# A change to a kernel

A Trainium2 kernel in raw Bass. Each change is traced through the code before it is run; then its result is given, and at the end why.

## The inputs

From the reference program:

~~~python
D_MODEL = 1024
BATCH = 1
SEQ = 2048
DEPTH = 1
CTX_LEN = 256
GRID_W = 64
CONV_WIDTH = 512
HGRN_WIDTH = 512
MIX_WIDTH = CONV_WIDTH + HGRN_WIDTH
HGRN_HEAD_DIM = 128
HGRN_HEADS = HGRN_WIDTH // HGRN_HEAD_DIM
CONV_K = 31
CONV_PAD = (CONV_K - 1) // 2
CHUNK = 64
N_EXPERTS = 16
EXPERT_FF = D_MODEL
CAPACITY_FACTOR = 2
N_MOD = 6
EPS = 1e-6
OFF_CONV_A = 0
OFF_CONV_B = OFF_CONV_A + CONV_WIDTH
OFF_Q = OFF_CONV_B + CONV_WIDTH
OFF_I = OFF_Q + HGRN_WIDTH
OFF_FF = OFF_I + HGRN_WIDTH
OFF_FB = OFF_FF + HGRN_WIDTH
OFF_G = OFF_FB + HGRN_WIDTH
IN_COLS = OFF_G + HGRN_WIDTH
kernel_name = 'hymba_conformer_hgrn2_ecmoe_dit'
_drawn_inputs = setup_inputs
def setup_inputs(seed: int = 0) -> dict:
    key = jax.random.key(seed)
    ks = jax.random.split(key, 21)
    f32 = jnp.float32
    def nrm(k, shape, scale):
        return jax.random.normal(k, shape, f32) * scale
    return {
        'x': nrm(ks[0], (BATCH, SEQ, D_MODEL), 1.0),
        'c': nrm(ks[1], (BATCH, D_MODEL), 1.0),
        'ctx': nrm(ks[2], (BATCH, CTX_LEN, D_MODEL), 1.0),
        'c_ctx': nrm(ks[3], (D_MODEL,), 1.0),
        'ada_w': nrm(ks[4], (DEPTH, D_MODEL, N_MOD * D_MODEL), D_MODEL ** -0.5),
        'ada_b': nrm(ks[5], (DEPTH, N_MOD * D_MODEL), 0.02),
        'norm1_g': 1.0 + nrm(ks[6], (DEPTH, D_MODEL), 0.02),
        'w_in': nrm(ks[7], (DEPTH, D_MODEL, IN_COLS), D_MODEL ** -0.5),
        'conv_taps': nrm(ks[8], (DEPTH, CONV_K, CONV_WIDTH), CONV_K ** -0.5),
        'conv_bias': nrm(ks[9], (DEPTH, CONV_WIDTH), 0.02),
        'conv_ln_g': 1.0 + nrm(ks[10], (DEPTH, CONV_WIDTH), 0.02),
        'conv_ln_b': nrm(ks[11], (DEPTH, CONV_WIDTH), 0.02),
        'hgrn_lb_logits': nrm(ks[12], (DEPTH + 1, 2, HGRN_WIDTH), 0.5),
        'hgrn_norm_g': 1.0 + nrm(ks[13], (DEPTH, HGRN_WIDTH), 0.02),
        'w_out': nrm(ks[14], (DEPTH, MIX_WIDTH, D_MODEL), MIX_WIDTH ** -0.5),
        'norm2_g': 1.0 + nrm(ks[15], (DEPTH, D_MODEL), 0.02),
        'router_w': nrm(ks[16], (DEPTH, D_MODEL, N_EXPERTS), D_MODEL ** -0.5),
        'w_gate': nrm(ks[17], (DEPTH, N_EXPERTS, D_MODEL, EXPERT_FF), D_MODEL ** -0.5),
        'w_up': nrm(ks[18], (DEPTH, N_EXPERTS, D_MODEL, EXPERT_FF), D_MODEL ** -0.5),
        'w_down': nrm(ks[19], (DEPTH, N_EXPERTS, EXPERT_FF, D_MODEL), EXPERT_FF ** -0.5),
        'final_g': 1.0 + nrm(ks[20], (D_MODEL,), 0.02),
    }
def setup_inputs(seed=0):
    import zlib
    import numpy as np
    out = dict(_drawn_inputs(seed))
    spreads = {}
    factors = {'ctx': 6.908,
     'c_ctx': 5.569,
     'norm1_g': 2.703,
     'conv_bias': 16.882,
     'conv_ln_g': 34.736,
     'conv_ln_b': 38.463,
     'hgrn_norm_g': 13.742,
     'final_g': 8.747,
     'norm2_g': 8.0}
    for name, (base, spread) in spreads.items():
        noise = np.random.default_rng([zlib.crc32(name.encode()), seed]).standard_normal(out[name].shape)
        drawn = base * np.exp(spread * noise) if base else spread * noise
        out[name] = __import__('jax').numpy.asarray(drawn.astype(out[name].dtype))
    for name, factor in factors.items():
        out[name] = (out[name] * factor).astype(out[name].dtype)
    return out
~~~

## The kernel

This version passes the check below. Parts that the changes do not touch are left out, as marked.

~~~python
from contextlib import ExitStack
import concourse.bass as bass
from concourse import mybir
F32 = mybir.dt.float32
BF16 = mybir.dt.bfloat16
I32 = mybir.dt.int32
U32 = mybir.dt.uint32
ACT = mybir.ActivationFunctionType
ALU = mybir.AluOpType
AX = mybir.AxisListType
P = 128
D = 1024
KD = D // P
# ... lines 14 to 16 left out
SEG = 512
# ... lines 18 to 25 left out
CH = 32
# ... lines 27 to 32 left out
class Mem:
    def __init__(self, nc, ctx, side=None):
        self.nc, self.ctx, self.side = nc, ctx, side
    def sb(self, name, shape, dt=F32):
        return self.ctx.enter_context(self.nc.sbuf_tensor(name, shape, dt, side=self.side))
    def ps(self, name, shape, dt=F32):
        return self.ctx.enter_context(self.nc.psum_tensor(name, shape, dt))
    def sem(self, name):
        return self.nc.alloc_semaphore(name)
# ... lines 42 to 57 left out
def modulate_stage(nc, K, I, scr, CW_):
    NCH = 4
    LATER = (4, 5)
    groups = [(0, 2)] + [(2 + 4 * s, 4) for s in range(NSEG)]
    NQ = len(groups) * KD
    with nc.cleanup_on_exit(), ExitStack() as ctx:
# ... lines 64 to 66 left out
        cmix = m.sb("cmix", [P, KD, CH])
        gsel = m.sb("gsel", [P, 2])
        big = m.sb("big", [P, NCH, KD, SEG])
        xc = CW_.first[:].rearrange("p a s k n -> p (a s k n)").bitcast(F32).rearrange("p (n d) -> p n d", d=D)
        xg1 = m.sb("xg1", [P, 4, D])
        modrow = m.sb("modrow", [P, 2 * D])
        adab = modrow[0:1].rearrange("p (n e) -> p n e", e=SEG)
        modc = m.sb("modc", [P, 2 * KD, 2])
        n1c = m.sb("n1c", [P, KD])
        A1 = m.sb("A1", [P, KD, 2])
        junk = m.sb("junk", [P, D], BF16)
        ss = m.sb("ss", [P, 5, 4])
        rstd = m.sb("rstd", [P, 5, 4])
        hf = m.sb("hf", [P, 4, SEG])
        pm = K["pab"]
        pt = [K["pout"][i // 2][:, i % 2] for i in range(4)]
        csil = m.sb("csil", [P, 2, KD])
        adab2 = m.sb("adab2", [1, 2, SEG])
        c_in, col_in, adab_in, ada_in, x_in = (m.sem("c_in"), m.sem("col_in"), m.sem("adab_in"), m.sems("ada_in", NCH + 2),
# ... lines 86 to 91 stand in the diff
        ada_v = I["ada_w"][0].rearrange("(p k) e -> p k e", k=KD)
        def rows_of(g):
            if g < 2:
                return (xc, xg1[:])[g]
            return big[:, g - 2].rearrange("p k e -> p (k e)").rearrange("p (n d) -> p n d", d=D)
        def later(n):
            if n == 4:
                return big[:, 3]
            return xg1[:].rearrange("p n d -> p (n d)").rearrange("p (k e) -> p k e", e=SEG)
        def on_dve(q):
            return q % 2 == 1
        def wait_lo(engine, q):
# ... lines 104 to 107 left out
        def lo(engine, q):
            g, k = divmod(q, KD)
            t0, n = groups[g]
# ... lines 111 to 113 left out
        with nc.Block() as block:
            @block.sync
            def _(sp):
                def load_rows(g):
                    t0, n = groups[g]
                    src = I["ctx"][0] if g == 0 else I["x"][0, (t0 - 2) * P:(t0 - 2 + n) * P, :]
                    if g >= 2:
                        sp.wait_ge(mod_ps, g - 1)
# ... lines 122 to 126 left out
                for g in range(2, len(groups)):
                    load_rows(g)
                    if g < 4:
                        CW_.load(sp, g - 2)
                for n in LATER:
                    if n == 4:
                        sp.wait_ge(mod_ps, NCH)
                    else:
                        sp.wait_ge(tp_ps, 2 * KD)
                    sp.dma_start(later(n), ada_v[:, :, n * SEG:(n + 1) * SEG]).then_inc(ada_in[n], 16)
                for s in range(2, 4):
# ... lines 138 to 144 stand in the diff
                with nc.allow_non_contiguous_dma(reason="1024 single norm weights into columns"):
                    pool.dma_start(n1c[:], I["norm1_g"][0].rearrange("(k p) -> p k", p=P)).then_inc(col_in, 16)
                for q in range(NQ):
                    if not on_dve(q):
                        pool.wait_ge(hi_ok, q + 1)
                        lo(nc.gpsimd, q)
                    if q in (KD + 4, KD + 6):
                        w = (q - KD - 4) // 2
                        pool.wait_ge(CW_.hi_ok, w + 1)
                        CW_.low(nc.gpsimd, w, CW_.first[:, 0, w], CW_.first[:, 1, w])
            @block.scalar
            def _(act):
# ... lines 157 to 159 left out
                act.dma_start(adab2[:], I["ada_b"][:, 4 * SEG:6 * SEG].rearrange("a (n e) -> a n e", e=SEG)).then_inc(adab_in, 16)
                act.wait_ge(c_in, 32)
                nc.scalar.activation(cth[:], cc[:], ACT.Tanh, scale=0.5).then_inc(c_th, 1)
                def square(g, j):
                    t0, n = groups[g]
# ... lines 165 to 170 left out
                    if j == n - 1:
                        act.wait_ge(ss_ok, t0 + n)
                        act.wait_ge(K["const_ok"], K["n_const"])
                        nc.scalar.activation(ss[:, g, 0:n], ss[:, g, 0:n], ACT.Sqrt, bias=K["eps"][:, 0:1],
                                             scale=1.0 / D).then_inc(std_ok, 1)
                for g in range(2):
                    for j in range(groups[g][1]):
                        square(g, j)
                act.wait_ge(a1_ok, 1)
                for g, (t0, n) in enumerate(groups):
                    s = 0 if g else 1
                    for k in range(KD):
                        q = g * KD + k
                        act.wait_ge(tp_ps, q + 1)
                        if q >= 4:
                            wait_lo(act, q - 4)
                        nc.scalar.activation(hf[:, q % 4, 0:n * P], pt[q % 4][:, 0:n * P], ACT.Identity,
                                             bias=modc[:, k, s:s + 1], scale=A1[:, k, s:s + 1]).then_inc(hf_ok, 1)
                        if g == 0 and k >= KD - 4:
                            square(2, k - (KD - 4))
                        if k >= KD - 4 and 1 <= g < len(groups) - 2:
                            square(g + 2, k - (KD - 4))
                        if g == 1 and k in (2, 4):
# ... lines 194 to 199 stand in the diff
                nc.vector.scalar_tensor_tensor(csil[:], cth[:], 1.0, cc[:], ALU.add, ALU.mult).then_inc(c_sil, 1)
                dve.wait_ge(c_sil, 1)
                nc.vector.tensor_scalar(K["sil"][:], csil[:, 0, :], 0.5, None, ALU.mult).then_inc(c_mix, 1)
                for s in range(2):
                    nc.vector.tensor_scalar(cmix[:, :, 16 * s:16 * s + 16],
                                            csil[:, s, :].unsqueeze(2).broadcast_to([P, KD, 16]), 0.5, None,
                                            ALU.mult).then_inc(c_mix, 1)
                dve.wait_ge(K["const_ok"], K["n_const"])
                nc.vector.tensor_reduce(gsel[:], K["ident"][:].rearrange("p (g s e) -> p s e g", g=4, s=2)[:, :, 0, :], AX.X, ALU.add)\
                    .then_inc(c_mix, 1)
                def mod_out(n):
                    dve.wait_ge(mod_ps, n + 1)
                    nc.vector.tensor_copy(modrow[:, n * SEG:(n + 1) * SEG], pm[n][:]).then_inc(mod_sb, 1)
                def inverse(g):
                    n = groups[g][1]
# ... lines 215 to 217 left out
                def normed(g, j):
                    row = rows_of(g)[:, j, :]
                    nc.vector.tensor_scalar(row, row, rstd[:, g, j:j + 1], None, ALU.mult).then_inc(xn_ok, 1)
# ... lines 221 to 224 left out
                for g in range(2):
                    inverse(g)
                    for j in range(groups[g][1]):
# ... lines 228 to 238 left out
                dve.wait_ge(a1_ok, 1)
                for g, (t0, n) in enumerate(groups):
                    s = 0 if g else 1
                    for k in range(KD):
                        q = g * KD + k
                        dve.wait_ge(hf_ok, q + 1)
                        nc.vector.tensor_copy(K["hhi"][:, k, t0 * P:(t0 + n) * P], hf[:, q % 4, 0:n * P]).then_inc(hi_ok, 1)
                        if on_dve(q):
                            dve.wait_ge(hi_ok, q + 1)
                            lo(nc.vector, q)
                        if k < 4 and 1 <= g < len(groups) - 1:
# ... lines 250 to 260 stand in the diff
                pe.wait_ge(c_mix, 4)
                pe.wait_ge(adab_in, 32)
                for n in range(NCH):
                    nc.tensor.matmul(pm[n][0:CH], K["ones"][0:1, 0:CH], adab[0:1, n, :], start=True, stop=False,
                                     skip_group_check=True)
                def column_groups(n):
                    pe.wait_ge(ada_in[n], 16)
                    for k in range(KD):
                        j = k % 4
                        last = nc.tensor.matmul(pm[n][j * CH:(j + 1) * CH], cmix[:, k, :], big[:, n, k, :],
                                                start=(0 < k < 4), stop=(k >= 4), skip_group_check=True)
                    last.then_inc(mod_ps, 1)
                def columns(q):
                    pe.wait_ge(mod_sb, q + 1)
                    for a in range(4):
                        j = 4 * q + a
                        last = nc.tensor.matmul(pt[q][:, 2 * a:2 * a + 2], modrow[:, j * P:(j + 1) * P], gsel[:], start=True,
                                                stop=True, skip_group_check=True)
                    last.then_inc(modc_ps, 1)
                def first_product(n, mm):
                    ab, r = divmod(mm, 3 * KD)
                    k, part = divmod(r, 3)
                    if r == 0:
                        pe.wait_ge(CW_.lo_ok, 2)
                        pe.wait_ge(hi_ok, (n + 2) * KD)
                        pe.wait_ge(lod_ok, (n + 2) * KD // 2)
                        pe.wait_ge(lop_ok, (n + 2) * KD // 2)
                        pe.wait_ge(mod_sb, ab + 1 if n == 0 else 5 + ab)
                    t0 = TC + n * SEG
                    w = CW_.first[:, part // 2, ab, k, :]
                    x = K["hlo" if part == 1 else "hhi"][:, k, t0:t0 + SEG]
                    ins = nc.tensor.matmul(K["pab"][2 * n + ab][:], w, x, start=(r == 0), stop=(r == 3 * KD - 1))
                    if mm == 6 * KD - 1:
                        ins.then_inc(CW_.ab_ps, 1)
# ... lines 295 to 300 left out
                for g, (t0, n) in enumerate(groups):
                    tiles += n
                    pe.wait_ge(xn_ok, tiles)
                    for k in range(KD):
                        q = g * KD + k
                        if q >= 4:
                            pe.wait_ge(hf_ok, q - 3)
                        else:
                            pe.wait_ge(modc_sb, q + 1)
                        for j in range(n):
                            last = nc.tensor.transpose(pt[q % 4][:, j * P:(j + 1) * P],
                                                       rows_of(g)[:, j, k * P:(k + 1) * P], K["ident"][:])
                        last.then_inc(tp_ps, 1)
# ... lines 314 to 329 stand in the diff
                for mm in range(3 * KD, 6 * KD):
                    first_product(1, mm)
class ConvWeights:
    SLAB = [(COL_A, 0), (COL_B, 1), (COL_A + P, 2), (COL_B + P, 3)]
    SLAB += [(COL_I + h * P, 4 + h) for h in range(HEADS)]
    SLAB += [(COL_A + 2 * P, 0), (COL_B + 2 * P, 1), (COL_A + 3 * P, 2), (COL_B + 3 * P, 3)]
    SLAB += [(COL_Q + h * P, h) for h in range(HEADS)] + [(COL_G + h * P, 4 + h) for h in range(HEADS)]
# ... lines 337 to 344 stand in the diff
    def low(self, engine, s, hi, out):
        engine.tensor_tensor(out, self.st[:, s % 4], hi, ALU.subtract).then_inc(self.lo_ok, 1)
    def load(self, sp, s):
        col = self.SLAB[s][0]
        sp.dma_start(self.st[:, s % 4], self.src[:, :, col:col + P]).then_inc(self.loaded[s % 4], 16)
class GateWeights:
    def __init__(self, m, I, st):
        self.src = I["w_in"][0].rearrange("(k p) n -> p k n", p=P)
        self.st = st[:, 0:2]
        self.hi = st[:, 2].rearrange("p k n -> p (k n)").bitcast(BF16).rearrange("p (d k n) -> p d k n", d=2, k=KD)
        self.lo = st[:, 3].rearrange("p k n -> p (k n)").bitcast(BF16).rearrange("p (d k n) -> p d k n", d=2, k=KD)
        self.loaded, self.hi_ok, self.lo_ok = m.sems("hw_in", 2), m.sem("hw_hi"), m.sem("hw_lo")
# ... lines 357 to 365 left out
def conv_stage(nc, K, I, scr, CW_, GW_):
    SLAB = CW_.SLAB
# ... lines 368 to 375 left out
        if n >= 1:
            KIND.insert(first + 1, ("mod", n - 1))
        LN_JOBS.append(range(first, first + WITH_LN + (n >= 1)))
    KIND.insert(-1, ("mod", NSEG - 1))
    REST = range(LN_JOBS[-1][-1] + 1, len(KIND))
    JOBS = len(KIND)
    MOD_JOB = [j for j in range(JOBS) if KIND[j][0] == "mod"]
    NB = 3
    EH = SEG // 2
    with nc.cleanup_on_exit(), ExitStack() as ctx:
        m = Mem(nc, ctx)
        wst = CW_.st
# ... lines 388 to 394 stand in the diff
        cb = m.sb("cb", [P, NCT])
        lg = m.sb("lg", [P, 2, NCT])
        sq = m.sb("sq", [P, NCT, SEG])
        rs = m.sb("rs", [P, SEG])
        y = m.sb("y", [P, 2, SEG])
        tl = m.sb("tl", [P, 2, SEG])
        mh = m.sb("mh", [P, 2, SEG], BF16)
        ml = m.sb("ml", [P, 2, SEG], BF16)
        ada = u[:].rearrange("p a t -> p (a t)").rearrange("p (s k e) -> p s k e", s=2, k=KD)
        msum = m.sb("msum", [P, SEG])
        adab = m.sb("adab", [NSEG, SEG])
        pa, pb = K["pab"][0::2], K["pab"][1::2]
        pmu, pva = pa, pb
        pjob = [K["pout"][i // 2][:, i % 2] for i in range(4)]
        job_ps, job_ok, job_out = m.sem("job_ps"), m.sem("job_ok"), m.sems("job_out", NB)
        gt_ok, gj_ok = m.sem("cgt_ok"), m.sem("cgj_ok")
        late_out = m.sems("late_out", NB)
# ... lines 412 to 418 stand in the diff
        y_ok, yh_ok, t_ok, o_ok, mh_ok, ml_ok = (m.sem("y_ok"), m.sem("yh_ok"), m.sem("t_ok"), m.sem("o_ok"),
                                                 m.sem("mh_ok"), m.sem("ml_ok"))
        m_out = m.sems("m_out", 2)
        ada_v = I["ada_w"][0].rearrange("(p k) e -> p k e", k=KD)
        LATE = range(JOBS - 3, JOBS)
        def high(w):
            return CW_.first[:, 0, w] if w < 2 else whi[:, w - 2]
        def low(w):
            return CW_.first[:, 1, w] if w < 2 else wlo[:, w - 2]
        def gates(j):
            return sum(KIND[i][0] == "g" for i in range(j + 1))
# ... lines 430 to 434 left out
        def to_store(j):
            what, r = KIND[j]
            if what == "v":
                return scr["v"][:, :, r, :].rearrange("h p d -> p h d"), jb[:, j % NB].rearrange("p (h d) -> p h d", h=HEADS)
            if what == "mod":
                return scr["modrows"][2 + r:3 + r, :], jb[0:1, j % NB]
            return scr[what][r // NSEG, :, r % NSEG * SEG:(r % NSEG + 1) * SEG], jb[:, j % NB]
        with nc.Block() as block:
            @block.sync
            def _(sp):
                for s in range(4, len(SLAB)):
                    sp.wait_ge(w_lo, s - 3)
                    CW_.load(sp, s)
# ... lines 448 to 450 left out
                sp.wait_ge(tap_ok, NCT * TAPS)
# ... lines 452 to 456 left out
                for n in range(NSEG):
                    for c in range(NCT):
# ... lines 459 to 464 left out
                        for part, buf in ((0, mh), (1, ml)):
                            dst = scr["mixed"][4 * n:4 * n + 4, :, part, c, :]
# ... lines 467 to 497 left out
            def _(act):
                def w_split(s):
                    act.wait_ge(w_in[s % 4], 16 * (s // 4 + 1))
                    if 8 <= s < 12:
                        act.wait_ge(ab_ps, NSEG * ((s - 8) // 2 + 1))
                    elif 12 <= s < 16:
                        act.wait_ge(ab_ps, NSEG * NCT)
                    elif s >= 16:
                        act.wait_ge(job_ps, JV)
                    CW_.high(nc, s, high(SLAB[s][1]))
                def job(j):
                    act.wait_ge(job_ps, j + 1)
                    if j >= NB:
                        act.wait_ge(job_out[j % NB], 16 * (j // NB))
                    if KIND[j][0] == "g":
                        nc.scalar.activation(jb[:, j % NB], pjob[j % 4], ACT.Tanh, scale=0.5).then_inc(gt_ok, 1)
                        return
                    rows = slice(0, 1) if KIND[j][0] == "mod" else slice(0, P)
                    nc.scalar.activation(jb[rows, j % NB], pjob[j % 4][rows], ACT.Copy).then_inc(job_ok, 1)
                for c in range(NCT):
                    for n in range(NSEG):
                        q = c * NSEG + n
# ... lines 520 to 526 stand in the diff
                        else:
                            job(q - NSEG)
                    if c < 2:
                        w_split(8 + 2 * c)
                        w_split(9 + 2 * c)
                for j in range(WITH_U, WITH_U + WITH_TAPS):
                    job(j)
                    for s in {WITH_U: (12, 13, 14, 15), JV: (16, 17, 18, 19)}.get(j, ()):
                        w_split(s)
                def squares(n):
                    for c in range(NCT):
                        act.wait_ge(xc_ok, n * NCT + c + 1)
# ... lines 539 to 541 left out
                nc.scalar.activation(GW_.lbd[:], GW_.lbd[:], ACT.Tanh, scale=0.5).then_inc(GW_.lb_ok, 1)
                squares(0)
                for n in range(NSEG):
# ... lines 545 to 550 left out
                    nc.scalar.activation(rs[:], rs[:], ACT.Exp, scale=-0.5).then_inc(rs_ok, 1)
# ... lines 552 to 564 left out
                    for c in range(NCT):
# ... lines 566 to 570 left out
                        nc.scalar.activation(y[:, q % 2], sl, ACT.Identity, bias=lg[:, 1, c:c + 1],
                                             scale=lg[:, 0, c:c + 1]).then_inc(yh_ok, 1)
                        act.wait_ge(yh_ok, q + 1)
                        nc.scalar.activation(tl[:, q % 2], y[:, q % 2], ACT.Tanh).then_inc(t_ok, 1)
# ... lines 575 to 584 left out
            def _(dve):
                def w_split(s):
                    dve.wait_ge(w_hi, s + 1)
                    w = SLAB[s][1]
                    CW_.low(nc.vector, s, high(w), low(w))
                def gated(c, n):
                    q = c * NSEG + n
                    dve.wait_ge(b_th, q + 1)
                    nc.vector.scalar_tensor_tensor(u[:, c % 2, n * SEG:(n + 1) * SEG], th[:, q % 2], 1.0, pa[q % 2][:],
                                                   ALU.add, ALU.mult).then_inc(u_ok, 1)
# ... lines 595 to 607 left out
                for c in range(NCT):
                    dve.wait_ge(u_ok, NSEG * (c + 1))
                    dve.wait_ge(par_ok, 2)
                    acc, up = co[:, c, :], u[:, c % 2, :]
                    nc.vector.tensor_scalar(acc, up, taps[:, c, PAD:PAD + 1], cb[:, c:c + 1], ALU.mult, ALU.add)\
                        .then_inc(tap_ok, 1)
                    steps += 1
                    a3, u3 = acc.rearrange("p (r w) -> p r w", w=GW), up.rearrange("p (r w) -> p r w", w=GW)
                    for k in range(TAPS):
# ... lines 617 to 625 left out
                        dve.wait_ge(tap_ok, steps)
                        nc.vector.scalar_tensor_tensor(o, i, taps[:, c, k:k + 1], o, ALU.mult, ALU.add).then_inc(tap_ok, 1)
# ... lines 628 to 638 left out
                dve.wait_ge(tap_ok, steps)
                def channel_sum(n):
# ... lines 641 to 643 left out
                    nc.vector.tensor_tensor(th[:], x[:, 0:2], x[:, 2:4], ALU.add).then_inc(sx_ok, 1)
                    dve.wait_ge(sx_ok, 2 * n + 1)
                    nc.vector.tensor_tensor(th[:, 0], th[:, 0], th[:, 1], ALU.add).then_inc(sx_ok, 1)
# ... lines 647 to 656 left out
                def modulation(e):
# ... lines 658 to 662 left out
                    nc.vector.tensor_scalar(out, ada[:, h, 0, :], K["sil"][:, 0:1], None, ALU.mult).then_inc(ada_ok, 1)
                    for k in range(1, KD):
                        dve.wait_ge(ada_ok, e * KD + k)
                        nc.vector.scalar_tensor_tensor(out, ada[:, h, k, :], K["sil"][:, k:k + 1], out, ALU.mult, ALU.add)\
# ... lines 667 to 722 left out
            def _(pe):
                def job(j):
# ... lines 725 to 733 left out
                    elif what == "mod":
                        pe.wait_ge(adab_in, 16)
                        pe.wait_ge(ada_ok, 2 * KD * (r + 1))
                        nc.tensor.matmul(bank[0:1, :], K["ones"][:, 0:1], msum[:], start=True, stop=False)
# ... lines 738 to 746 left out
                for c in range(NCT):
                    pe.wait_ge(w_lo, (2, 4, 10, 12)[c])
                    for n in range(2 if c == 0 else 0, NSEG):
                        q = c * NSEG + n
                        if q >= 2:
                            pe.wait_ge(u_ok, q - 1)
                        t0 = TC + n * SEG
                        for s, bank in ((2 * c % 4, pa), (2 * c % 4 + 1, pb)):
# ... lines 755 to 757 left out
                        last.then_inc(ab_ps, 1)
# ... lines 759 to 762 left out
                def mean(n):
# ... lines 764 to 766 left out
                    nc.tensor.matmul(pmu[n % 2][:], K["mean_cw"][:], th[:, 0], start=True, stop=True).then_inc(mu_ps, 1)
# ... lines 768 to 785 left out
def heads_stage(nc, K, I, scr, GW_):
# ... lines 787 to 789 left out
    BLK = P // CH
# ... lines 791 to 835 left out
    with nc.cleanup_on_exit(), ExitStack() as ctx:
# ... lines 837 to 869 left out
        pm = m.ps("hpm", [P, SEG])
# ... lines 871 to 891 left out
        lpm = [pm[:], pj[1], po[0][:], po[1][:]]
# ... lines 893 to 898 left out
        def diagonal(p, n, j0=0, count=BLK):
            base = KX[:, p, j0 * (P + CH):j0 * (P + CH) + 1]
            return bass.AP(base.tensor, base.offset, [list(base.ap[0]), [BLK * P, n], [P + CH, count], [1, CH]])
        def towards(p, n, i, j0, count):
            return KX[:, p].rearrange("p (t i s) -> p t i s", i=BLK, s=P)[:, 0:n, i, j0 * CH:(j0 + count) * CH]\
                .rearrange("p t (b j) -> p t b j", j=CH)
# ... lines 905 to 917 left out
        with nc.Block() as block:
            @block.sync
            def _(sp):
# ... lines 921 to 924 left out
                def load(h):
                    wait(sp, u_ps, U(h, 2 - NU))
                    hv = scr["v"][bass.ds(h, 1)].rearrange("h p t d -> p (h t) d")
                    hq = scr["q"][bass.ds(h, 1)].rearrange("h p t -> p (h t)")
# ... lines 929 to 940 left out
                def store(r, js):
                    for j in js:
                        wait(sp, hml_ok, r * NSEG + j + 1)
                        for part, buf in ((1, ml), (0, mh)):
                            n = READ[j]
                            dst = scr["mixed"][4 * n:4 * n + 4, :, part, bass.ds(r + NCT, 1), :]
# ... lines 947 to 949 left out
                def one(h, prev, cur, nxt):
# ... lines 951 to 954 left out
                    if cur:
                        wait(sp, hm_ok, h * NSEG)
                        sp.dma_start(gT[:], scr["g"][bass.ds(h, 1)].rearrange("h p t -> p (h t)")).then_inc(g_in, 16)
# ... lines 958 to 967 left out
                for t in range(2):
                    sp.dma_start(K["out_mx"][t][:, :, 0:KD - 1], scr["mixed"][t, :, :, 0:KD - 1, :]).then_inc(mx_in, 16)
                wait(sp, mx_in, 32)
            @block.gpsimd
            def _(pool):
# ... lines 973 to 982 left out
                def decay_k(h, i):
                    h, i = at(h, i)
                    p, n, nt = i % 2, size(i), tiles(i)
                    b4 = lambda t: t[:, p, 0:n].rearrange("p (t b j) -> p t b j", b=BLK, j=CH)
# ... lines 987 to 992 left out
                    nc.gpsimd.tensor_tensor(b4(KK), diagonal(p, nt), se[:, p, 0:nt, 4:8].unsqueeze(3)
                                            .broadcast_to([P, nt, BLK, CH]), ALU.mult).then_inc(kd_ok, 1)
                    if UNITS[i][1] >= 0:
                        for to, j0, count, c in cross(p):
                            nc.gpsimd.tensor_tensor(towards(p, nt, to, j0, count), diagonal(p, nt, j0, count),
                                                    se[:, p, 0:nt, c:c + count].unsqueeze(3)
                                                    .broadcast_to([P, nt, count, CH]), ALU.mult).then_inc(kx_ok, 1)
# ... lines 1000 to 1019 left out
            def _(act):
# ... lines 1021 to 1024 left out
                def gate(h, i):
# ... lines 1026 to 1031 left out
                    nc.scalar.activation(g, pj[p][:, 0:n], ACT.Relu, bias=capz[:, 0:1], scale=-1.0).then_inc(th_ok, 1)
                    wait(act, th_ok, U(h, i) + 1)
                    nc.scalar.activation(g, g, ACT.Exp, bias=capz[:, 0:1], scale=-1.0).then_inc(ez_ok, 1)
                    wait(act, ez_ok, U(h, i) + 1)
                    nc.scalar.activation(g, g, ACT.Ln, bias=1.0).then_inc(sp_ok, 1)
                def logs(h, i):
# ... lines 1038 to 1042 left out
                    nc.scalar.activation(KK[:, p, 0:n], KK[:, p, 0:n], ACT.Exp, bias=lh[:, d, 0:1], scale=-1.0).then_inc(kk_ok, 1)
# ... lines 1044 to 1046 left out
                    nc.scalar.activation(E[:, p, 0:n], KK[:, p, 0:n], ACT.Ln, bias=1.0, scale=-1.0).then_inc(lf_ok, 1)
                def exps(h, i):
# ... lines 1049 to 1055 left out
                    nc.scalar.activation(B[:, p, 0:n], B[:, p, 0:n], ACT.Exp, scale=-1.0).then_inc(eb_ok, 1)
# ... lines 1057 to 1074 left out
                def mean_log(r, j):
# ... lines 1076 to 1078 left out
                    nc.scalar.activation(rsb[:, j % 2], pm[:], ACT.Ln, bias=K["eps"][:, 0:1]).then_inc(ln_ok, 1)
                def inverse_root(r, j):
                    wait(act, ln_ok, r * NSEG + j + 1)
                    nc.scalar.activation(rsb[:, j % 2], rsb[:, j % 2], ACT.Exp, scale=-0.5).then_inc(rs_ok, 1)
# ... lines 1083 to 1133 left out
                def last_inverse_root(j):
                    wait(act, ln_ok, LAST * NSEG + j + 1)
                    nc.scalar.activation(lrs[j], lrs[j], ACT.Exp, scale=-0.5).then_inc(rs_ok, 1)
# ... lines 1137 to 1148 left out
            def _(dve):
# ... lines 1150 to 1157 left out
                def sums(h, i):
                    h, i = at(h, i)
                    p, n, nt, d = i % 2, size(i), tiles(i), UNITS[i][0]
                    mid, end = (CH // 2 - 1, P - 1) if d == 0 else (CH // 2, 0)
# ... lines 1162 to 1166 left out
                    b4 = B[:, p, 0:n].rearrange("p (t b j) -> p t b j", b=BLK, j=CH)
# ... lines 1168 to 1174 left out
                    nc.vector.tensor_tensor(b4, b4, s3[:, :, 0:4].unsqueeze(3).broadcast_to([P, nt, BLK, CH]),
# ... lines 1176 to 1193 left out
                def decay_q_start(h, i):
# ... lines 1195 to 1201 left out
                    b4 = lambda t: t[:, p].rearrange("p (t b j) -> p t b j", b=BLK, j=CH)
                    nc.vector.tensor_tensor(b4(QI), b4(E), se[:, p, :, 0:4].unsqueeze(3).broadcast_to([P, ST, BLK, CH]),
# ... lines 1204 to 1338 left out
            def _(pe):
                def project(h, i, mm):
                    h, i = at(h, i)
                    d, n, t0 = UNITS[i][0], size(i), tok0(i)
                    k = mm // 3
                    if mm == 0:
                        wait(pe, w_lo, h * 2 + d + 1)
                        wait(pe, th_ok, U(h, i - 1))
                    w = (whi, whi, wlo)[mm % 3][:, d, k, :]
                    x = K[("hhi", "hlo", "hhi")[mm % 3]][:, k, t0:t0 + n]
                    ins = nc.tensor.matmul(pj[i % 2][:, 0:n], w, x, start=(mm == 0), stop=(mm == 3 * KD - 1))
                    if mm == 3 * KD - 1:
# ... lines 1351 to 1359 left out
                def score(h, i, n):
# ... lines 1361 to 1368 left out
                    keys = max((n % BLK + 1) * CH, KEYS_MIN) if p == 0 else P
                    ins = nc.tensor.matmul(pat[0:keys, n * CH:(n + 1) * CH], KX[:, p, n * P:n * P + keys],
                                           E[:, p, n * CH:(n + 1) * CH], start=True, stop=True)
# ... lines 1372 to 1388 left out
                def output(h, i, mm):
# ... lines 1390 to 1394 left out
                    if mm == (0 if second else ST):
# ... lines 1396 to 1400 left out
                    if mm < ST:
                        if second:
                            nc.tensor.matmul(po[p][:, mm * P:(mm + 1) * P], v[:, v0 + mm, :],
                                             AT[:, seg_of(i), mm * P:(mm + 1) * P], start=(mm == 0), stop=False,
                                             skip_group_check=True)
                    else:
                        n = mm - ST
                        t = order(i)[n]
                        _, b, k = start(i, n)
                        ins = nc.tensor.matmul(po[p][:, t * P:(t + 1) * P], S[:, d, b, k, :], QI[:, p, t * P:(t + 1) * P],
                                               start=(n == 0 and not second), stop=(n == ST - 1), skip_group_check=True)
                        if n == ST - 1:
                            ins.then_inc(o_ps, 1)
                def mean(r, j):
                    wait(pe, osq_ok, r * NSEG + j + 1)
                    wait(pe, ln_ok, r * NSEG + j)
                    nc.tensor.matmul(pm[:], K["mean_p"][:], sqb[:, j % 2], start=True, stop=True).then_inc(ms_ps, 1)
                for i in range(1, 3):
                    for mm in range(3 * KD):
                        project(0, i, mm)
                transposes(0, 0)
                def one(h, prev, cur, nxt):
                    for i in range(NU):
                        ahead = there(i + 3, prev, cur, nxt)
                        for mm in range(ST):
                            if cur:
                                update(h, i, mm)
                            if ahead:
                                project(h, i + 3, mm)
                        for mm in range(2 * ST):
                            if there(i - 1, prev, cur, nxt):
                                output(h, i - 1, mm)
                            if ahead and mm < ST:
                                project(h, i + 3, ST + mm)
                            if mm == ST - 1:
                                for r, j in due(h, i, 9, prev, cur):
                                    mean(r, j)
                        near = there(i + 1, prev, cur, nxt)
                        if near:
                            transposes(h, i + 1)
                        for n in range(ST * BLK):
                            if ahead:
                                project(h, i + 3, 2 * ST + n)
                            if near:
# ... lines 1445 to 1453 left out
                for mm in range(2 * ST):
                    output(LAST, NU - 1, mm)
# ... lines 1456 to 1474 left out
class Selection:
# ... lines 1476 to 1479 left out
    def __init__(self, m):
# ... lines 1481 to 1486 left out
        self.before = m.sb("before", [P, P], BF16)
# ... lines 1488 to 1491 left out
        self.x1_out, self.row_out = m.sems("x1_out", 2), m.sems("orow_out", 2)
# ... lines 1493 to 1497 left out
    def second_gate(self, nc, pe, K, part):
        for i in part:
            n, k = divmod(i, KD)
            row = K["pout"][0][0:1, n, :]
# ... lines 1502 to 1504 left out
            nc.tensor.matmul(row, K["sil"][:, k:k + 1], self.gada[:, n, k, :], start=(k == 0), stop=False)
            if k == KD - 1:
                nc.tensor.matmul(row, K["ones"][0:1, 0:1], self.gadab[0:1, n, :], start=False, stop=True).then_inc(self.g_ps, 1)
# ... lines 1508 to 1520 left out
def outproj_stage(nc, K, I, scr, SEL):
    with nc.cleanup_on_exit(), ExitStack() as ctx:
        m = Mem(nc, ctx)
        whi, wlo = K["out_hi"], K["out_lo"]
        rw = m.sb("rw", [P, KD, CH])
# ... lines 1526 to 1536 left out
        row32 = m.sb("row", [P, 2, ROWW], I32)
        row = row32[:].bitcast(BF16)
# ... lines 1539 to 1559 left out
        x1_out, row_out = SEL.x1_out, SEL.row_out
# ... lines 1561 to 1571 left out
        with nc.Block() as block:
            @block.sync
            def _(sp):
                def load_mixed(t, p, n):
                    wait(sp, out_ps[p], n)
                    sp.dma_start(mx[p][:, :, 0:KD - 1], scr["mixed"][bass.ds(t, 1), :, :, 0:KD - 1, :]
# ... lines 1578 to 1581 left out
                def store_x1(t, p, n):
                    wait(sp, x1_ok[p], n + 1)
                    sp.dma_start(tile_rows(scr["y"], t), x1[:, p]).then_inc(x1_out[p], 16)
                def store_row(t, p, n):
                    wait(sp, pr_ok[p], n + 1)
                    wait(sp, lo_ok[p], n + 1)
                    sp.dma_start(tile_rows(scr["rows"], t), row32[:, p]).then_inc(row_out[p], 16)
# ... lines 1589 to 1608 left out
            def _(pool):
                nc.gpsimd.memset(rw[:, :, NE:CH], 0.0).then_inc(rz_ok, 1)
                SEL.constants(nc, pool, K)
            @block.scalar
            def _(act):
                nc.scalar.activation(whi[:, 6:8], K["out_st"][:, 6:8], ACT.Copy).then_inc(w_hi, 1)
                for j, r in enumerate((0, 2, 1)):
                    act.dma_start(mrow[:, j], scr["modrows"][2 * r:2 * r + 2, :].rearrange("a n -> (a n)")
# ... lines 1617 to 1619 left out
                def front(t, p, n):
# ... lines 1621 to 1623 left out
                    nc.scalar.activation(st[:, p, 1:2], st[:, p, 0:1], ACT.Sqrt, bias=K["eps"][:, 0:1], scale=1.0 / D)\
                        .then_inc(sd_ok[p], 1)
                def cast(p, n):
                    wait(act, h2_ok[p], n + 1)
                    wait(act, row_out[p], n * 16)
                    nc.scalar.activation(row[:, p, 0:D], h2[:, p], ACT.Copy).then_inc(hi_ok[p], 1)
# ... lines 1630 to 1664 left out
            def _(dve):
# ... lines 1666 to 1670 left out
                nc.vector.tensor_reduce(pick[:], K["ident"][:].rearrange("p (g e) -> p e g", e=CH)[:, 0:NE, :], AX.X, ALU.add)\
# ... lines 1672 to 1697 left out
                def low(p, n):
                    wait(dve, hi_ok[p], n + 1)
                    nc.vector.tensor_tensor(row[:, p, D:2 * D], h2[:, p], row[:, p, 0:D], ALU.subtract).then_inc(lo_ok[p], 1)
# ... lines 1701 to 1733 left out
            def _(pe):
# ... lines 1735 to 1758 left out
                def logits(p, n):
# ... lines 1760 to 1764 left out
                    for k in range(KD):
                        g = k % 4 * CH
                        last = nc.tensor.matmul(plgT[p][g:g + CH], rw[:, k, :], h2T[:, k * P:(k + 1) * P], start=(k < 4),
                                                stop=(k >= 4), skip_group_check=True)
                    last.then_inc(lt_ps[p], 1)
                def gathered(p, n):
# ... lines 1771 to 1774 left out
                    nc.tensor.matmul(plg[p], lgT[:, p], pick[:], start=True, stop=True, skip_group_check=True)\
# ... lines 1776 to 1838 left out
def topk_stage(nc, K, I, scr, EW, SEL):
    NCK, W, STEPS = SEL.NCK, SEL.W, SEL.STEPS
    with nc.cleanup_on_exit(), ExitStack() as ctx:
        m = Mem(nc, ctx)
        pr, onesw, same, before = SEL.pr, SEL.onesw, SEL.same, SEL.before
        near = Mem(nc, ctx, "right")
        tmp = near.sb("tmp", [P, 3, W])
        gt = near.sb("gt", [P, W])
        eq = near.sb("eq", [P, W])
        cg = near.sb("cg", [P, W])
        ce = near.sb("ce", [P, W])
        slot = near.sb("slot", [P, W])
        cand = near.sb("cand", [P, 2, 3])
        cnt3 = near.sb("cnt3", [P, 2, 3], BF16)
        acc = near.sb("accp", [P, 2, 4])
        cnt = near.sb("cnt", [P, 2], BF16)
        base = near.sb("base", [P, 4])
        sT = near.sb("sT", [P, NE, NCK, 2])
# ... lines 1857 to 1862 left out
        grow = near.sb("grow", [1, 2, SEG])
        g_ps, g_sb, g_out = SEL.g_ps, m.sem("g_sb"), m.sem("g_out")
        fin, ofs, slo, trp, ve = m.sem("tfin"), m.sem("tofs"), m.sem("tslo"), m.sem("ttrp"), m.sem("tve")
        with nc.Block() as block:
# ... lines 1867 to 1876 left out
            def _(sp):
                for i in range(2):
                    sp.wait_ge(SEL.x1_out[i], 16 * NT // 2)
                    sp.wait_ge(SEL.row_out[i], 16 * NT // 2)
# ... lines 1881 to 1883 left out
                sp.dma_start(scr["modrows"][6:8, :].rearrange("(a n) e -> a n e", a=1), grow[:]).then_inc(g_out, 16)
# ... lines 1885 to 1964 left out
def moe_stage(nc, K, I, scr, EW, out):
    NB, NS, HALVES, HEAD_START = EW.NB, EW.NS, EW.HALVES, EW.HEAD_START
    wst, whi, wlo, w_in, w_hi, w_lo = EW.st, EW.hi, EW.lo, EW.loaded, EW.hi_ok, EW.lo_ok
    with nc.cleanup_on_exit(), ExitStack() as ctx:
# ... lines 1969 to 2018 left out
        def experts(engine, prep, body, last=None):
# ... lines 2020 to 2022 left out
        with nc.Block() as block:
            @block.sync
            def _(sp):
# ... lines 2026 to 2045 left out
                def row_group(g):
                    for t in range(4 * g, 4 * g + 4):
                        sp.dma_start(row_tile(t), scr["y"][t * P:(t + 1) * P, :]).then_inc(yt_in[g], 16)
# ... lines 2049 to 2058 left out
            def _(pool):
                pool.dma_start(g2[:], scr["modrows"][6:8, :].rearrange("a n -> (a n)").partition_broadcast(P))\
# ... lines 2061 to 2064 left out
                def prep(e, first=False):
# ... lines 2066 to 2072 left out
                    for s in range(2):
                        pool.indirect_dma_start(out=rows32[:, s, :], out_offset=None, in_=scr["rows"],
                                                in_offset=bass.IndirectOffsetOnAxis(ap=idn[:, s:s + 1], axis=0))\
                            .then_inc(got, 16)
                def body(e, nxt):
# ... lines 2078 to 2080 left out
                    for s in range(2):
# ... lines 2082 to 2084 left out
                        pool.indirect_dma_start(out=scr["y"], out_offset=bass.IndirectOffsetOnAxis(ap=idc[:, s:s + 1], axis=0),
                                                in_=ysb[:, s, :], in_offset=None, compute_op=ALU.add).then_inc(put, 16)
                def last(e, nxt):
                    wait(pool, put, e * 32)
                    for s in range(2):
                        pool.indirect_dma_start(out=ygat[:, s, :], out_offset=None, in_=scr["y"],
# ... lines 2091 to 2107 left out
            def _(act):
# ... lines 2109 to 2122 left out
                def hidden(e, j, nxt):
# ... lines 2124 to 2128 left out
                    nc.scalar.activation(thb[:, j % 2], pgu[j % 2][:, 0, :], ACT.Tanh, scale=0.5).then_inc(mth_ok, 1)
# ... lines 2130 to 2134 left out
                def row_squares(n):
# ... lines 2136 to 2141 left out
                    nc.scalar.activation(junk[:, 0:D], row_tile(t), ACT.Square, scale=D ** -0.5,
# ... lines 2143 to 2147 left out
                def gathered_squares(q):
# ... lines 2149 to 2152 left out
                    nc.scalar.activation(junk[:, D:D + SEG], ygat[:, s, c * SEG:(c + 1) * SEG], ACT.Square, scale=D ** -0.5,
# ... lines 2154 to 2373 left out
def build(nc, I, out, debug=False):
    kind = "ExternalOutput" if debug else "Internal"
    scr = {
        "modrows": nc.dram_tensor("s_modrows", [8, SEG], F32, kind=kind).ap(),
        "q": nc.dram_tensor("s_q", [HEADS, P, T], F32, kind=kind).ap(),
        "g": nc.dram_tensor("s_g", [HEADS, P, T], F32, kind=kind).ap(),
        "v": nc.dram_tensor("s_v", [HEADS, P, TC // P + NT, P], F32, kind=kind).ap(),
        "mixed": nc.dram_tensor("s_mixed", [NT, P, 2, KD, P], BF16, kind=kind).ap(),
        "rows": nc.dram_tensor("s_rows", [T, ROWW], I32, kind=kind).ap(),
        "y": nc.dram_tensor("s_y", [T, D], F32, kind=kind).ap(),
    }
    with ExitStack() as whole:
        m = Mem(nc, whole)
        selecting = ExitStack()
        K = {"ident": m.sb("ident", [P, P]), "identb": m.sb("identb", [P, P], BF16), "ones": m.sb("ones", [P, P]),
             "sil": m.sb("sil", [P, KD]), "mean_cw": m.sb("mean_cw", [P, P]), "mean_p": m.sb("mean_p", [P, P]), "eps": m.sb("eps", [P, 1]),
             "const_ok": m.sem("const_ok"), "n_const": 8,
             "iot": m.sb("iot", [P, P]), "pcol": m.sb("pcol", [P, 1]), "tcol": m.sb("tcol", [P, P // NE, 2])}
        with nc.Block() as block:
            @block.gpsimd
            def _(pool):
                for t, val in (("ident", 0.0), ("identb", 0.0), ("ones", 1.0), ("mean_cw", 1.0 / CW),
# ... lines 2396 to 2401 left out
        with ExitStack() as mixer:
            mm = Mem(nc, mixer)
            K["hhi"] = mm.sb("hhi", [P, KD, TC + T], BF16)
            K["hlo"] = mm.sb("hlo", [P, KD, TC + T], BF16)
            early = ExitStack()
            CW_ = ConvWeights(mm, I, Mem(nc, early, "right"))
            GW_ = GateWeights(mm, I, CW_.st)
            K["pout"] = [Mem(nc, selecting).ps(f"pout{i}", [P, 2, SEG]) for i in range(2)]
            K["pab"] = [Mem(nc, early).ps(f"pab{i}", [P, SEG]) for i in range(4)]
            modulate_stage(nc, K, I, scr, CW_)
            conv_stage(nc, K, I, scr, CW_, GW_)
# ... lines 2413 to 2420 left out
            heads_stage(nc, K, I, scr, GW_)
            SEL = Selection(Mem(nc, selecting, "right"))
            outproj_stage(nc, K, I, scr, SEL)
# ... lines 2424 to 2426 left out
        with nc.cleanup_on_exit(), ExitStack() as experts:
            EW = ExpertWeights(Mem(nc, experts), I)
            topk_stage(nc, K, I, scr, EW, SEL)
            selecting.close()
            moe_stage(nc, K, I, scr, EW, out)
# ... lines 2432 to 2449 left out
~~~

## The check

Each version is built for the chip and then run in the instruction-level simulator with its race detector on. The run must end, and the outputs must be finite and agree with the reference within bounds. A version can fail by a data race, a semaphore race, a deadlock, NaN or inf, wrong values, a read of memory that it has not written, or a refusal by the build. The simulator fills memory that was never written with NaN and refuses most reads of bytes that still belong to an earlier tile.

## Change 1, to the kernel above

~~~diff
--- before.py
+++ after.py
@@ -86,6 +86,7 @@
                                                m.sems("x_in", len(groups)))
         c_th, c_sil, c_mix, row_out = m.sem("c_th"), m.sem("c_sil"), m.sem("c_mix"), m.sem("row_out")
         mod_ps, mod_sb, modc_ps, modc_sb = m.sem("mod_ps"), m.sem("mod_sb"), m.sem("modc_ps"), m.sem("modc_sb")
+        part_sb, part_ps = m.sem("part_sb"), m.sem("part_ps")
         a1_ok, ss_ok, std_ok, rstd_ok, xn_ok = m.sem("a1_ok"), m.sem("ss_ok"), m.sem("std_ok"), m.sem("rstd_ok"), m.sem("xn_ok")
         tp_ps, hf_ok, hi_ok, lod_ok, lop_ok = (m.sem("tp_ps"), m.sem("hf_ok"), m.sem("hi_ok"), m.sem("lod_ok"),
                                                m.sem("lop_ok"))
@@ -138,7 +139,7 @@
                     CW_.load(sp, s)
                 for n in LATER:
                     sp.wait_ge(mod_sb, n + 1)
-                    sp.dma_start(scr["modrows"][n - 4:n - 3, :], modrow[0:1, (n - 4) * SEG:(n - 3) * SEG]).then_inc(row_out, 16)
+                    sp.dma_start(scr["modrows"][n - 4:n - 3, :], modrow[0:1, (n - 2) * SEG:(n - 1) * SEG]).then_inc(row_out, 16)
                 sp.wait_ge(row_out, 32)
             @block.gpsimd
             def _(pool):
@@ -194,6 +195,8 @@
                             w = (k - 2) // 2
                             act.wait_ge(CW_.loaded[w], 16)
                             CW_.high(nc, w, CW_.first[:, 0, w])
+                act.wait_ge(CW_.ab_ps, 1)
+                nc.scalar.activation(CW_.th[:, 0], K["pab"][1][:], ACT.Tanh, scale=0.5).then_inc(CW_.b_th, 1)
             @block.vector
             def _(dve):
                 dve.wait_ge(c_th, 1)
@@ -250,11 +253,16 @@
                             if k == 0:
                                 inverse(g + 1)
                             normed(g + 1, k)
-                        if (g, k) in ((3, 7), (4, 6)):
+                        if (g, k) in ((3, 6), (4, 6)):
                             c = LATER[g - 3]
                             dve.wait_ge(mod_ps, c + 1)
                             dve.wait_ge(modc_ps, 4)
-                            nc.vector.tensor_copy(modrow[0:1, (c - 4) * SEG:(c - 3) * SEG], pm[2 + c % 2][0:1, :]).then_inc(mod_sb, 1)
+                            nc.vector.tensor_copy(modrow[:, (c - 4) * SEG:(c - 3) * SEG], pm[2 + c % 2][:]).then_inc(part_sb, 1)
+                        if (g, k) in ((4, 3), (5, 2)):
+                            c = LATER[g - 4]
+                            dve.wait_ge(part_ps, c - 3)
+                            nc.vector.tensor_tensor(modrow[0:1, (c - 2) * SEG:(c - 1) * SEG], pm[2 + c % 2][0:1, :],
+                                                    adab2[0:1, c - 4, :], ALU.add).then_inc(mod_sb, 1)
             @block.tensor
             def _(pe):
                 pe.wait_ge(K["const_ok"], K["n_const"])
@@ -314,16 +322,21 @@
                         i = (g - 2) * KD + k - 5
                         if 0 <= i < 2 * KD:
                             c, kk = LATER[i // KD], i % KD
-                            row = pm[2 + c % 2][0:1, :]
+                            j = kk % 4
                             if kk == 0:
                                 pe.wait_ge(ada_in[c], 16)
                                 pe.wait_ge(mod_sb, c % 2 + 3)
-                            nc.tensor.matmul(row, K["sil"][:, kk:kk + 1], later(c)[:, kk, :], start=(kk == 0), stop=False)
+                            last = nc.tensor.matmul(pm[2 + c % 2][j * CH:(j + 1) * CH], cmix[:, kk, :], later(c)[:, kk, :],
+                                                    start=(kk < 4), stop=(kk >= 4), skip_group_check=True)
                             if kk == KD - 1:
-                                nc.tensor.matmul(row, K["ones"][0:1, 0:1], adab2[0:1, c - 4, :], start=False,
-                                                 stop=True).then_inc(mod_ps, 1)
+                                last.then_inc(mod_ps, 1)
                             for mm in range(3 * i, 3 * i + 3):
                                 first_product(0, mm)
+                        if (g, k) in ((4, 1), (5, 0)):
+                            c = LATER[g - 4]
+                            pe.wait_ge(part_sb, c - 3)
+                            nc.tensor.matmul(pm[2 + c % 2][0:1, :], gsel[:, 0:1], modrow[:, (c - 4) * SEG:(c - 3) * SEG],
+                                             start=True, stop=True).then_inc(part_ps, 1)
                         if g == len(groups) - 1:
                             for mm in range(3 * k, 3 * k + 3):
                                 first_product(1, mm)
@@ -337,8 +350,9 @@
     def __init__(self, m, I, near):
         self.st = m.sb("wst", [P, 4, KD, P])
         self.loaded, self.hi_ok, self.lo_ok = m.sems("cw_in", 4), m.sem("cw_hi"), m.sem("cw_lo")
-        self.ab_ps = m.sem("ab_ps")
+        self.ab_ps, self.b_th = m.sem("ab_ps"), m.sem("b_th")
         self.first = near.sb("wfirst", [P, 2, 2, KD, P], BF16)
+        self.th = near.sb("th", [P, 2, SEG])
         self.src = I["w_in"][0].rearrange("(k p) n -> p k n", p=P)
     def high(self, nc, s, out):
         nc.scalar.activation(out, self.st[:, s % 4], ACT.Copy).then_inc(self.hi_ok, 1)
@@ -388,7 +402,7 @@
         whi = m.sb("whi", [P, 6, KD, P], BF16)
         wlo = m.sb("wlo", [P, 6, KD, P], BF16)
         jb = m.sb("jb", [P, NB, SEG])
-        th = m.sb("th", [P, 2, SEG])
+        th = CW_.th
         u = m.sb("u", [P, 2, T])
         co = m.sb("co", [P, NCT, T])
         taps = m.sb("taps", [P, NCT, TAPS])
@@ -412,7 +426,7 @@
         par_in, par_ok = m.sem("par_in"), m.sem("par_ok")
         w_in, w_hi, w_lo = CW_.loaded, CW_.hi_ok, CW_.lo_ok
         ada_in, adab_in, ada_ok = m.sems("cada_in", 2), m.sem("cadab_in"), m.sem("cada_ok")
-        ab_ps, b_th, u_ok, tap_ok = CW_.ab_ps, m.sem("b_th"), m.sem("u_ok"), m.sem("tap_ok")
+        ab_ps, b_th, u_ok, tap_ok = CW_.ab_ps, CW_.b_th, m.sem("u_ok"), m.sem("tap_ok")
         sx_ok, ss_ok = m.sem("sx_ok"), m.sem("css_ok")
         mu_ps, xc_ok, sq_ok, va_ps, ln_ok, rs_ok = (m.sem("mu_ps"), m.sem("xc_ok"), m.sem("sq_ok"), m.sem("va_ps"),
                                                     m.sem("cln_ok"), m.sem("rs_ok"))
@@ -520,7 +534,8 @@
                         act.wait_ge(ab_ps, q + 1)
                         if q >= 2:
                             act.wait_ge(u_ok, q - 1)
-                        nc.scalar.activation(th[:, q % 2], pb[q % 2][:], ACT.Tanh, scale=0.5).then_inc(b_th, 1)
+                        if q:
+                            nc.scalar.activation(th[:, q % 2], pb[q % 2][:], ACT.Tanh, scale=0.5).then_inc(b_th, 1)
                         if c == 0:
                             for s in ((), (2, 3, 4, 5), (6,), (7,))[n]:
                                 w_split(s)
~~~

### Trace

1. The diff, hunk by hunk.
 - New semaphores `part_sb` and `part_ps`.
 - SP stores chunks 4 and 5 from `modrow` columns `(n-2)*SEG` instead of `(n-4)*SEG`.
 - ACT gains a Tanh from `pab[1]` into `CW_.th[:, 0]` at the end of the modulate stage, incrementing `CW_.b_th`.
 - DVE copies the whole bank `pm[2 + c % 2]` to `modrow` at (3,6) and (4,6), incrementing `part_sb`. It adds `adab2` at (4,3) and (5,2), incrementing `mod_sb`.
 - PE spreads the eight products of each late chunk over four column groups using `cmix`. It sums them through `gsel` at (4,1) and (5,0), incrementing `part_ps`.
 - `ConvWeights` gains `b_th` and `th`, 4096 bytes per partition; `conv_stage` uses both under those names.
 - `conv_stage` skips the first Tanh when `q` is 0.

2. Size of the group list. `groups = [(0, 2)] + [(2 + 4 * s, 4) for s in range(NSEG)]`. The line defining `NSEG` is left out, but three printed facts fix it. `SEQ` is 2048 and `SEG` is 512. The row load takes rows `(t0 - 2) * P` up to four tiles on from an x of 16 tiles, so only s = 0..3 stay in bounds. `ss` and `rstd` are `[P, 5, 4]`, indexed by g. Hence NSEG = 4, `len(groups)` = 5, g runs 0..4, and NQ is 40.

3. SP stores. For n = 4 the columns are 1024 to 1536, for n = 5 they are 1536 to 2048. `modrow` is `[P, 2 * D]`, 2048 columns, so the slices are in bounds. SP waits `mod_sb` at 5 and then at 6, so six increments are required. Who supplies them is taken up in steps 6 and 7.

4. Column groups on PE. `i = (g - 2) * KD + k - 5`. Chunk 4 runs from i = 0 at (2,5) to i = 7 at (3,4); chunk 5 from i = 8 at (3,5) to i = 15 at (4,4). For kk = 0..3, j = kk and start is true, each in its own 32-partition quadrant; for kk = 4..7 the product accumulates in the same quadrant. Does one start clear another group's bits? The Trainium skill's PSUM page gives a zero region of the bank times the written quadrants, so the quadrants are independent here. All 128 partitions of the bank get written, 32 columns of `cmix` per group. `mod_ps` rises to 5 at (3,4) and 6 at (4,4). The arithmetic holds: `gsel[:, 0]` picks the s = 0 rows of `ident` by group, and sixteen identical cmix columns per s leave one chosen row per group.

5. DVE copy at (3,6), chunk 4. It waits `mod_ps` >= 5, posted by PE at (3,4), and `modc_ps` >= 4, so `columns` has finished reading the old `modrow`. PE needs nothing newer from DVE to reach (3,4). The copy fills `modrow[:, 0:512]` on all partitions and sets `part_sb` to 1. This part closes.

6. DVE add for chunk 4 at (4,3). It waits `part_ps` >= 1 and then posts the fifth `mod_sb`. The first four come from `mod_out`, matching `columns(q)` waiting on `q + 1`. The old fifth increment came at (3,7), before g = 4; it is now at (4,3), behind a PE matmul at (4,1). Does anything on PE need the fifth before (4,1)? `first_product` says, at r == 0: `pe.wait_ge(mod_sb, ab + 1 if n == 0 else 5 + ab)`. For n = 1 and ab = 0 that is `mod_sb` >= 5. Its caller is `if g == len(groups) - 1:` followed by `for mm in range(3 * k, 3 * k + 3): first_product(1, mm)`. With len 5 this is g = 4, and mm = 0 falls at k = 0, i.e. (4,0).

 PE's program order:
 - (4,0): transposes for q = 32, chunk 5 work at i = 11, then `first_product(1, 0)` waits `mod_sb` >= 5.
 - (4,1): transposes for q = 33, chunk 5 work at i = 12, then waits `part_sb` >= 1 and increments `part_ps`.

 DVE's program order: at (4,3) it waits `hf_ok` >= 36 first, then `part_ps` >= 1, then posts `mod_sb` = 5.

 So PE at (4,0) waits for an increment DVE makes only after PE's own (4,1). Moreover `hf_ok` 36 needs `tp_ps` 36, which needs PE's transposes at (4,3). With PE stopped after q = 32, DVE stops waiting for `hf_ok` 34. Can another increment lift `mod_sb` to 5? The other printed sources are `mod_out(n)`, and that is for the four banks `pm[0..3]`: a fifth call would index past the four-entry list. The lines calling it are partly left out, yet the list bounds it. No escape is visible; the cycle is closed on every schedule.

7. The second chunk. The pairs `(5, 0)` on PE and `(5, 2)` on DVE never occur, as g ends at 4. So `part_ps` never reaches 2 and `mod_sb` never reaches 6. SP's `sp.wait_ge(mod_sb, 6)` for n = 5 and PE's `first_product(1, 24)`, which wants 5 + 1 = 6, would both wait for ever even if step 6 were absent. This is a second independent hang.

8. ACT Tanh. It waits `ab_ps` >= 1, posted at `first_product(0, 47)`, i.e. i = 15 at (4,4). It reads `pab[1]`, whereas PE later writes `pab[2]` and `pab[3]`; different banks. `th` is a separate tensor from `first`, which `xc` aliases. With the conv skip at q = 0, `b_th` counts 1 from here and 2 onward from q = 1, so `b_th >= q + 1` agrees.

9. Space in the modulate stage, bytes per partition. `hhi` and `hlo` 73728, `wst` 16384, `first` 8192, `th` 4096, `cmix` 1024, `big` 65536, `xg1` 16384, `modrow` 8192, `junk` 2048, `hf` 8192, `adab2` 4096, the small tiles `gsel`, `modc`, `n1c`, `A1`, `ss`, `rstd`, `csil` 456, and `cc` with `cth` about 128 if shaped like `csil`: 208456. The constants in `K` add 2920, giving 211376. The Trainium skill's SBUF page gives about 208 KiB usable, 212992. About 1600 bytes remain for what is left out of `GateWeights` and for padding. It probably fits, but the total cannot be fully formed, so a refusal stays a small possibility.

10. Operand legality of the new matmul: stationary `gsel[:, 0:1]`, moving `modrow` 128 x 512 in fp32, output one row of 512 words, one bank. The DVE add has one PSUM input and one SBUF input on partition 0. Both are legal, and `adab2` is awaited on `adab_in` by PE before the chain that leads there.

11. Weighing. The faults are the cycle PE (4,0) -> `mod_sb` 5 -> DVE (4,3) -> `part_ps` 1 -> PE (4,1), met first and on every schedule, and the absent g = 5 steps behind it. Before that point the new copies and column groups are ordered by `mod_ps` and `modc_ps`, so no race is expected earlier. The forecast is a deadlock in the modulate stage, with a space refusal the only noticeable alternative.

Verdict before the run: it deadlocks (chance of passing: 2 in 100).

### Result

The version deadlocked.

~~~text
DeadlockException: Deadlock detected!
simulate(): machine quiescent with 53 timeline(s) still parked — deadlock:
  core 0 I-101: parked on SemWait { wait: SyncWait { sync_type: semaphore, id: 135, ant_name: Some("mod_sb"), wait_mode: sem_ge_imm, wait_value: Some(5), wait_reg: None }, receive_overhead_ns: 0 }
  core 0 I-147: parked on SemWait { wait: SyncWait { sync_type: semaphore, id: 147, ant_name: Some("hi_ok"), wait_mode: sem_ge_imm, wait_value: Some(35), wait_reg: None }, receive_overhead_ns: 35 }
  core 0 I-316: parked on SemWait { wait: SyncWait { sync_type: semaphore, id: 145, ant_name: Some("tp_ps"), wait_mode: sem_ge_imm, wait_value: Some(34), wait_reg: None }, receive_overhead_ns: 4 }
  core 0 I-503: parked on SemWait { wait: SyncWait { sync_type: semaphore, id: 146, ant_name: Some("hf_ok"), wait_mode: sem_ge_imm, wait_value: Some(34), wait_reg: None }, receive_overhead_ns: 7 }
[cut]
~~~

## Trying a fix

Steps 6 and 7 found it. ACT's `tp_ps` 34 and DVE's `hf_ok` 34 show PE stopped before q = 33; `mod_sb` 5 is the missing count, and the message is cut. The repair must move both sum-and-add pairs to positions that exist and precede the waits on `mod_sb`.

~~~diff
--- before.py
+++ after.py
@@ -259,6 +259,6 @@
                             dve.wait_ge(modc_ps, 4)
                             nc.vector.tensor_copy(modrow[:, (c - 4) * SEG:(c - 3) * SEG], pm[2 + c % 2][:]).then_inc(part_sb, 1)
-                        if (g, k) in ((4, 3), (5, 2)):
-                            c = LATER[g - 4]
+                        if (g, k) in ((3, 7), (4, 7)):
+                            c = LATER[g - 3]
                             dve.wait_ge(part_ps, c - 3)
                             nc.vector.tensor_tensor(modrow[0:1, (c - 2) * SEG:(c - 1) * SEG], pm[2 + c % 2][0:1, :],
@@ -333,6 +333,6 @@
                             for mm in range(3 * i, 3 * i + 3):
                                 first_product(0, mm)
-                        if (g, k) in ((4, 1), (5, 0)):
-                            c = LATER[g - 4]
+                        if (g, k) in ((3, 7), (4, 7)):
+                            c = LATER[g - 3]
                             pe.wait_ge(part_sb, c - 3)
                             nc.tensor.matmul(pm[2 + c % 2][0:1, :], gsel[:, 0:1], modrow[:, (c - 4) * SEG:(c - 3) * SEG],
~~~

DVE's copies at (3,6) and (4,6) need only PE's transposes at those positions, so PE's sums at (3,7) and (4,7) can run. DVE's adds then post `mod_sb` 5 and 6 before `first_product(1, 0)` and `first_product(1, 24)` need them. Each add reads its bank before that product overwrites it. No space is added. The remaining risk is a fault hidden behind the deadlock, perhaps in the carried-over `th`; it looks small. Chance of passing: 88 in 100.

The patched version passed the check.

The pass confirms that the deadlock is gone and that the space fits; the patched version was not run on a chip. The patch cures the fault and keeps the change, but leaves one position between each copy and its sum, where the change meant three for chunk 4. DVE's copies do not "need only PE's transposes at those positions": they also wait for `mod_ps` 5 or 6 and `modc_ps` 4. Nor must both pairs move: delaying `first_product(1, 0)` could have served chunk 4.

## Why change 1 failed

The code alone decides this: a wait can be met only if none of the steps that lead to its increment stands behind it in the waiting engine's own stream. That follows from each engine running its stream in order. Before the change, DVE's copy at (3,7) posted the fifth increment with no later PE step in between.

A chip would hang too (not run): the Trainium skill's hang page names unsatisfiable semaphore waits as a cause.

The trace in hindsight. The forecast was right. Steps 6 and 7 decided it and hold; the patched version brings both pairs within g = 4 and ahead of the waits on them. Step 2 inferred `NSEG` from printed shapes, step 6 leaned on left-out `mod_out` calls, and step 9's sum rested on a guessed `cc` and `cth`; the result shows that the build accepted the space, since the simulator ran.

To carry over. When a semaphore's increment is moved behind a new round trip between two engines, list, in the partner engine's program order, every wait that needs that increment, directly or through another engine. Confirm that the partner's half of the trip comes before the first of them and at loop indices that occur. Waits for lower counts that earlier increments already meet do not matter.
